# A change to a kernel

A Trainium2 kernel in Tile. Each change is traced through the code before it is run; then its result is given, and at the end why.

## The inputs

From the reference program:

~~~python
D_MODEL = 1024
BATCH = 1
SEQ = 512
DEPTH = 1
DEC_BATCH = 8
DEC_SEQ = 8
PAST_LEN = 4096
PAGE_SIZE = 128
N_MEM = 256
RW_HEAD = 64
RW_WIDTH = D_MODEL
RW_HEADS = RW_WIDTH // RW_HEAD
DECAY_LORA = 64
AAA_LORA = 64
RW_SHIFT = 3 * RW_WIDTH + DECAY_LORA + AAA_LORA
LRU_WIDTH = D_MODEL
LRU_BLOCKS = 16
LRU_BLOCK = LRU_WIDTH // LRU_BLOCKS
CONV_W = 4
LRU_C = 8.0
XA_HEADS = 4
XA_WIDTH = D_MODEL
XA_HEAD = XA_WIDTH // XA_HEADS
N_BRANCH = 3
IN_COLS = RW_SHIFT + RW_WIDTH + 2 * LRU_WIDTH + 2 * XA_WIDTH + N_BRANCH * D_MODEL
NORM_EPS = 1e-6
GN_EPS = 64e-5
L2_EPS = 1e-12
kernel_name = "rwkv7_rglru_xattn_gated_hybrid_step"
_first_inputs = setup_inputs
_narrow_inputs = setup_inputs
~~~

The reference program's inputs, by name, type and shape:

~~~text
x_prompt: float32 [1, 512, 1024]
x_sample: float32 [8, 8, 1024]
mem_prompt: float32 [1, 256, 1024]
state_rwkv: float32 [1, 8, 16, 64, 64]
state_shift: float32 [1, 8, 3200]
state_lru: float32 [1, 8, 1024]
state_conv: float32 [1, 8, 3, 1024]
cache_mem_k: float32 [1, 8, 256, 4, 256]
cache_mem_v: float32 [1, 8, 256, 4, 256]
g_norm: float32 [1, 1024]
w_in: float32 [1, 1024, 11392]
mu_shift: float32 [1, 3200]
w0: float32 [1, 1024]
w_decay: float32 [1, 64, 1024]
a0: float32 [1, 1024]
w_aaa: float32 [1, 64, 1024]
k_k: float32 [1, 1024]
k_a: float32 [1, 1024]
r_k: float32 [1, 16, 64]
gn_g: float32 [1, 1024]
gn_b: float32 [1, 1024]
conv_w: float32 [1, 4, 1024]
conv_b: float32 [1, 1024]
w_rg_a: float32 [1, 16, 64, 64]
b_rg_a: float32 [1, 1024]
w_rg_x: float32 [1, 16, 64, 64]
b_rg_x: float32 [1, 1024]
lru_lambda: float32 [1, 1024]
g_mem: float32 [1, 1024]
w_mem_kv: float32 [1, 1024, 2048]
w_br_a: float32 [1, 1024, 1024]
w_br_b: float32 [1, 1024, 1024]
w_br_c: float32 [1, 1024, 1024]
w_out: float32 [1, 1024, 1024]
g_final: float32 [1024]
~~~

## The kernel

This version passes the check below. Parts that the changes do not touch are left out, as marked.

~~~python
import math
from contextlib import ExitStack
import concourse.bass as bass
import concourse.tile as tile
from concourse import mybir
from concourse._compat import with_exitstack
from concourse.masks import make_identity
F32 = mybir.dt.float32
F32R = mybir.dt.float32r
I32 = mybir.dt.int32
AF = mybir.ActivationFunctionType
ALU = mybir.AluOpType
AX = mybir.AxisListType
PSUM = bass.MemoryType.PSUM
DRAM = bass.MemoryType.DRAM
P = 128
D = 1024
KC = 8
TP = 512
NB = 8
NS = 8
N = TP + NB * NS
HN = N // 2
C = 64
NCH = N // C
HD = 64
NM = 256
XH = 4
XD = 256
NORM_EPS = 1e-6
GN_EPS = 64e-5
L2_EPS = 1e-12
LDC = -0.5 * math.exp(-0.5)
C_U = 0
C_ZA = 3200
C_XB = 4224
C_ZB = 5248
C_Q = 6272
C_ZC = 7296
C_G = 8320
class Kern:
    def __init__(self, ctx, tc, ins, outs):
        self.ctx, self.tc, self.nc = ctx, tc, tc.nc
        self.i, self.o = ins, outs
        nc = self.nc
        self.cst = ctx.enter_context(tc.tile_pool(name="cst", bufs=1, reuse_waits="tile"))
        self.wp = ctx.enter_context(tc.tile_pool(name="wp", bufs=2, reuse_waits="tile"))
        self.psj = ctx.enter_context(tc.tile_pool(name="psj", bufs=2, space=PSUM))
        self.ps = ctx.enter_context(tc.tile_pool(name="ps", bufs=4, space=PSUM))
        self.dq = 0
    def dma(self, out, in_):
        self.nc.sync.dma_start(out, in_)
    def psb(self, name):
        return self.ps.tile([P, 512], F32, tag="ps1", name=name)
    def ps2(self, name):
        return self.psj.tile([P, 1024], F32, tag="psj", name=name)
    def rsqrt(self, pool, y, x, pn, n):
        nc = self.nc
        t = pool.tile([P, n], F32, tag=f"rsq{n}", name="rsq")
        ti = t.bitcast(I32)
        nc.vector.tensor_single_scalar(ti[:pn], x.bitcast(I32), 1, op=ALU.logical_shift_right)
        nc.vector.tensor_scalar(y.bitcast(I32), ti[:pn], -1, 0x5F3759DF, op0=ALU.mult, op1=ALU.add)
        nc.vector.tensor_scalar(x, x, -0.5, None, op0=ALU.mult)
        for _ in range(3):
            nc.vector.tensor_mul(t[:pn], y, y)
            nc.vector.tensor_mul(t[:pn], t[:pn], x)
            nc.vector.scalar_tensor_tensor(y, t[:pn], 1.5, y, op0=ALU.add, op1=ALU.mult)
    def constants(self):
        nc, cst = self.nc, self.cst
        self.ident = cst.tile([P, P], F32, name="ident")
        make_identity(nc, self.ident)
        self.maskc = cst.tile([P, P], F32, name="maskc")
        self.masks = cst.tile([P, P], F32, name="masks")
        with self.tc.tile_pool(name="ctmp", bufs=1, reuse_waits="tile") as tp:
            mb = tp.tile([P, P], F32, name="mb")
# ... lines 76 to 83 left out
            bm = tp.tile([P, 2, 8, 8], F32, name="bm")
            bm2 = tp.tile([P, 2, 8, 8], F32, name="bm2")
# ... lines 86 to 95 left out
            self.bmask = cst.tile([P, 8], F32, name="bmask")
            nc.gpsimd.tensor_copy(self.bmask, bm[:, 0, :, 0])
        self.bm4 = cst.tile([P, 4, 32], F32, name="bm4")
# ... lines 99 to 101 left out
        self.bones = cst.tile([P, P], F32R, name="bones")
# ... lines 103 to 105 left out
        self.bones2 = cst.tile([P, 2], F32, name="bones2")
# ... lines 107 to 109 left out
        self.smask = cst.tile([P, N], F32, name="smask")
# ... lines 111 to 113 left out
    def params(self, tp):
        nc, cst, i = self.nc, self.cst, self.i
        off, srcs = {}, {}
        first = ["g_mem", "g_norm"]
# ... lines 118 to 130 left out
        self.par = cst.tile([P, nt * P], F32, name="par")
        rows = [16] + [min(P, pos - t * P) for t in range(1, nt)]
        raws = [tp.tile([P, P], F32, name=f"praw{t}") for t in range(nt)]
# ... lines 134 to 141 left out
        def fetch(t):
            pt = self.psb(f"pt{t}")
            nc.tensor.transpose(pt[:, :rows[t]], raws[t][:rows[t], :], self.ident[:rows[t], :rows[t]])
            nc.vector.tensor_copy(self.par[:, t * P:t * P + rows[t]], pt[:, :rows[t]])
        self.off = off
        par = self.par
        def pv(nm, j=0, n=1):
            return par[:, off[nm] + j:off[nm] + j + n]
# ... lines 150 to 152 left out
    def derived(self):
        nc, cst, pv = self.nc, self.cst, self.pv
        def der(nm, n):
            return cst.tile([P, n], F32, name=nm)
        self.omu = der("omu", 25)
        nc.vector.tensor_scalar(self.omu, pv("mu_shift", 0, 25), -1.0, 1.0, op0=ALU.mult, op1=ALU.add)
        self.half = der("half", 40)
        for q, nm in enumerate(["w0", "a0", "k_a", "b_rg_a", "b_rg_x"]):
            nc.vector.tensor_scalar(self.half[:, 8 * q:8 * q + 8], pv(nm, 0, 8), 0.5, None, op0=ALU.mult)
        self.w0h, self.a0h, self.kah, self.bah, self.bxh = (self.half[:, 8 * q:8 * q + 8] for q in range(5))
        self.kac = der("kac", 8)
        nc.vector.tensor_scalar(self.kac, self.kah, -1.0, 1.0, op0=ALU.mult, op1=ALU.add)
        self.nkk = der("nkk", 8)
        nc.vector.tensor_scalar(self.nkk, pv("k_k", 0, 8), -1.0, None, op0=ALU.mult)
    def softplus(self):
        nc, pv = self.nc, self.pv
        self.c4 = self.cst.tile([P, 8], F32, name="c4")
        t1 = self.cst.tile([P, 8], F32, name="sp1")
        nc.scalar.activation(t1, pv("lru_lambda", 0, 8), AF.Abs)
        nc.scalar.activation(t1, t1, AF.Exp, scale=-1.0)
        nc.scalar.activation(t1, t1, AF.Ln, bias=1.0)
        nc.vector.tensor_scalar(self.c4, pv("lru_lambda", 0, 8), -1.0, 0.0, op0=ALU.mult, op1=ALU.max)
        nc.vector.tensor_add(self.c4, self.c4, t1)
        nc.vector.tensor_scalar(self.c4, self.c4, -4.0, None, op0=ALU.mult)
    def norm_load(self, tp, src, rows):
        nc = self.nc
        nt = len(src)
        ss = tp.tile([P, nt], F32, name="ss")
        nc.vector.memset(ss, 1.0)
        xs = []
        for t in range(nt):
            x = tp.tile([P, D], F32, name=f"x{t}")
            self.dma(x[:rows[t], :], src[t])
            xs.append(x)
        return xs, ss
    def norm_scale(self, tp, xs, ss, rows):
        nc = self.nc
        nt = len(xs)
        rs = tp.tile([P, nt], F32, name="rs")
        for t in range(nt):
            junk = tp.tile([P, D], F32, tag="junk", name="junk", bufs=1)
            nc.scalar.activation(junk[:rows[t], :], xs[t][:rows[t], :], AF.Square, accum_out=ss[:rows[t], t:t + 1])
        nc.vector.tensor_scalar(ss, ss, 1.0 / D, NORM_EPS, op0=ALU.mult, op1=ALU.add)
        self.rsqrt(tp, rs, ss, P, nt)
        for t in range(nt):
            r = rows[t]
            nc.vector.tensor_scalar(xs[t][:r, :], xs[t][:r, :], rs[:r, t:t + 1], None, op0=ALU.mult)
    def norm_t(self, xs, rows, gname, hi, lo, k):
        nc = self.nc
        tot = sum(rows)
        pt = self.ps2(f"pt{k}")
        c0 = 0
        for x, r in zip(xs, rows):
            nc.tensor.transpose(pt[:, c0:c0 + r], x[:r, k * P:(k + 1) * P], self.ident[:r, :r])
            c0 += r
        g = self.pv(gname, k)
        nc.scalar.activation(hi[:, k, :], pt[:, :tot], AF.Copy, scale=g)
        nc.vector.scalar_tensor_tensor(lo[:, k, :], pt[:, :tot], g, hi[:, k, :].bitcast(F32),
                                       op0=ALU.mult, op1=ALU.subtract)
    def weight(self, w, c0):
        nc = self.nc
        raw = self.wp.tile([P, KC, P], F32, tag="wraw", name="wraw")
        self.dma(raw, w[:, c0:c0 + P].rearrange("(k p) c -> p k c", p=P))
        hi = self.wp.tile([P, KC, P], F32R, tag="whi", name="whi")
        lo = self.wp.tile([P, KC, P], F32R, tag="wlo", name="wlo")
        nc.scalar.copy(hi, raw)
        nc.vector.tensor_sub(lo, raw, hi.bitcast(F32))
        return hi, lo
    def rows_out(self, src, dsts):
        nc = self.nc
        for c0, n, parts in dsts:
            pt = self.psb("ro")
            nc.tensor.transpose(pt[:n, :P], src[:, c0:c0 + n], self.ident)
            rb = self.cst.tile([P, P], F32, tag="rowbuf", name="rowbuf", bufs=2)
            nc.scalar.copy(rb[:n, :], pt[:n, :P])
            for r0, m, d in parts:
                self.dma(d, rb[r0:r0 + m, :])
class Unit:
    def __init__(self, w, c0, x, use, label):
        self.w, self.c0, self.x, self.use, self.label = w, c0, x, use, label
        self.wt = None
class Stream:
    def __init__(self, K):
        self.K = K
        self.first, self.fill = [], []
        self.cur = self.nxt = None
        self.k = 0
        self.done = set()
    def add(self, *units):
        self.first.extend(units)
    def add_fill(self, *units):
        self.fill.extend(units)
    def pick(self):
        if self.first:
            return self.first.pop(0)
        return self.fill.pop(0) if self.fill else None
    def load(self, u):
        if u is not None and u.wt is None:
            u.wt = self.K.weight(u.w, u.c0)
    def step(self):
        K = self.K
# ... lines 254 to 280 left out
        return True
    def go(self, n):
        for _ in range(n):
            if not self.step():
                return
    def until(self, label):
        while label not in self.done:
            assert self.step(), label
def token_ext(t, halo, n=NS):
    pr = t[:, 0:halo + TP]
    sm = t[:, halo + TP:halo + TP + NB * (halo + n)].rearrange("p (b s) -> p b s", s=halo + n)
    return pr, sm
def smp(t):
    return t[:, TP:N].rearrange("p (b s) -> p b s", s=NS)
XE = 3 + TP + NB * (3 + NS)
def spill_units(K, pool):
    nc, w = K.nc, K.i["w_in"][0]
    x = (K.xh, K.xl)
    def tile_():
        return pool.tile([P, XE], F32, tag="flt", name="flt", bufs=2)
    def gate(dst):
        def use(ps):
            t = tile_()[:, 0:N]
            nc.scalar.activation(t, ps, AF.Tanh, scale=0.5)
            K.dma(dst, t)
        return use
    def silu2(dst, src=None):
        def use(ps):
            t = tile_()[:, 0:N]
            nc.scalar.activation(t, ps, AF.Tanh, scale=0.5)
            nc.vector.scalar_tensor_tensor(t, t, 1.0, ps, op0=ALU.add, op1=ALU.mult)
            if src is not None:
                o = tile_()[:, 0:N]
                K.dma(o, src)
                nc.vector.scalar_tensor_tensor(t, t, 0.5, o, op0=ALU.mult, op1=ALU.mult)
            K.dma(dst, t)
        return use
    def conv_in(j):
        def use(ps):
            sc = K.par[:, K.off["state_conv"]:K.off["state_conv"] + 192].rearrange("p (b r j) -> p b r j", b=8, r=3)
            t = tile_()
            xp, xs = token_ext(t, 3)
            nc.gpsimd.memset(xp[:, 0:3], 0.0)
            nc.gpsimd.tensor_copy(xs[:, :, 0:3], sc[:, :, :, j])
            nc.scalar.copy(xp[:, 3:], ps[:, 0:TP])
            nc.scalar.copy(xs[:, :, 3:], smp(ps))
            K.dma(K.xbd[j], t)
        return use
    us = [Unit(w, C_G + D * b + P * j, x, gate(K.gd[b, j]), f"g{b}{j}") for b in (2, 0, 1) for j in range(KC)]
    us += [Unit(w, C_ZC + P * j, x, silu2(K.ocz[j], K.ocd[j]), f"zc{j}") for j in range(KC)]
    us += [Unit(w, C_XB + P * j, x, conv_in(j), f"xb{j}") for j in range(KC)]
    us += [Unit(w, C_ZB + P * j, x, silu2(K.zbd[j]), f"zb{j}") for j in range(KC)]
    return us
def branch_units(K, pool, b, w, oh, ol, place, out=None):
    nc = K.nc
    def mk(j):
        def use(pb):
            t = pool.tile([P, N], F32, tag="gtt", name="gtt", bufs=2)
            K.dma(t, K.gd[b, j])
            m = K.merged[:, j, :]
            if place == "first":
                nc.vector.scalar_tensor_tensor(m, t, 1.0, pb, op0=ALU.add, op1=ALU.mult)
                return
            nc.vector.scalar_tensor_tensor(t, t, 1.0, pb, op0=ALU.add, op1=ALU.mult)
            if place == "mid":
                nc.gpsimd.tensor_add(m, m, t)
            else:
                nc.vector.tensor_add(t, t, m)
                split(nc, out[0][:, j, :], out[1][:, j, :], t, 0.5)
        return Unit(w, P * j, (oh, ol), use, f"br{b}{j}")
    return [mk(j) for j in range(KC)]
def load_split(K, pool, src, oh, ol):
    nc = K.nc
    for k in range(KC):
        t = pool.tile([P, N], F32, tag="oxl", name="oxl", bufs=3)
        K.dma(t, src[k])
        split(nc, oh[:, k, :], ol[:, k, :], t)
def lru_phase(K, o2, then):
    nc, tc, i, pv = K.nc, K.tc, K.i, K.pv
    st = K.st
    lo_st = K.cst.tile([P, 9, 8], F32, name="lru_st")
    cv_st = K.cst.tile([P, 9, 3, 8], F32, name="conv_st")
    with tc.tile_pool(name="lru", bufs=2, reuse_waits="tile") as lp, tc.tile_pool(name="lruc", bufs=1, reuse_waits="tile") as lc:
        wbd = []
        for q, nm in enumerate(("w_rg_a", "w_rg_x")):
            w = lc.tile([P, KC, P], F32, name=f"wbd{q}")
# ... lines 367 to 371 left out
        AE = TP + NB * 9
# ... lines 373 to 375 left out
        def conv(j):
            xe = lp.tile([P, XE], F32, tag="xe", name="xe")
# ... lines 378 to 381 left out
            t = lp.tile([P, XE], F32, tag="cva", name="cva")
            M = XE - 3
# ... lines 384 to 387 left out
            xc = lp.tile([P, N], F32, tag="xc", name="xc")
# ... lines 389 to 392 left out
        def gates(j):
            if j % 4 == 0:
                args[j // 4] = lp.tile([P, 4, N], F32, tag="args", name="args", bufs=1)
# ... lines 396 to 398 left out
            for q, bh in enumerate((K.bah, K.bxh)):
# ... lines 400 to 403 left out
                g = lp.tile([P, N], F32, tag=f"g{q}", name=f"g{q}")
# ... lines 405 to 409 left out
            ae = lp.tile([P, AE], F32, tag="ae", name="ae", bufs=4)
# ... lines 411 to 414 left out
            th = lp.tile([P, AE], F32, tag="th", name="th")[:, 0:N]
# ... lines 416 to 418 left out
            gx = lp.tile([P, N], F32, tag="gx", name="gx", bufs=4)
            nc.vector.scalar_tensor_tensor(gx, gi, 1.0, xc, op0=ALU.add, op1=ALU.mult)
            keep[j] = (ae, gx)
        def scan(j):
            ar = args[j // 4][:, j % 4, :]
            ae, gx = keep[j]
            z2 = lp.tile([P, N], F32, tag="z2", name="z2")
            K.dma(z2, K.zbd[j])
            be = lp.tile([P, AE], F32, tag="th", name="be")
# ... lines 428 to 431 left out
            he = lp.tile([P, XE], F32, tag="cva", name="he")[:, 0:AE]
            nc.vector.tensor_tensor_scan(he, ae, be, 0.0, op0=ALU.mult, op1=ALU.add)
            hp_, hs_ = token_ext(he, 0, 9)
            nc.gpsimd.tensor_copy(lo_st[:, 0, j:j + 1], hp_[:, TP - 1:TP])
            nc.gpsimd.tensor_copy(lo_st[:, 1:9, j:j + 1], hs_[:, :, 8:9])
            o = lp.tile([P, N], F32, tag="g0", name="lo")
            nc.vector.scalar_tensor_tensor(o[:, 0:TP], hp_, 0.5, z2[:, 0:TP], op0=ALU.mult, op1=ALU.mult)
            nc.vector.scalar_tensor_tensor(smp(o), hs_[:, :, 1:9], 0.5, smp(z2), op0=ALU.mult, op1=ALU.mult)
            split(nc, ohl[0][:, j, :], ohl[1][:, j, :], o)
        for j in range(KC):
            conv(j)
            st.go(8 if j < 4 else 4)
            gates(j)
            if j == 0:
                then()
            st.go(8 if j < 4 else 4)
            if j % 4 == 3:
                if j == 3:
                    st.until("br27")
                    ohl = [o2.tile([P, KC, N], F32R, tag=tag, name=tag) for tag in ("oh", "ol")]
                a = args[j // 4]
                nc.scalar.activation(a, a, AF.Sqrt)
                for jj in range(j - 3, j + 1):
                    scan(jj)
                    st.go(3)
    lf = lo_st.rearrange("p a b -> p (a b)")
    K.rows_out(lf, [(0, 72, [(0, 8, K.o["lru_p"].rearrange("a b (j c) -> (a b j) c", c=P)),
# ... lines 459 to 463 left out
    return ohl
def split(nc, hi, lo, src, scale=None):
    if scale is None:
        nc.scalar.copy(hi, src)
        nc.vector.tensor_sub(lo, src, hi.bitcast(F32))
    else:
        nc.scalar.activation(hi, src, AF.Copy, scale=scale)
        nc.vector.scalar_tensor_tensor(lo, src, scale, hi.bitcast(F32), op0=ALU.mult, op1=ALU.subtract)
def memory(K, mh, ml, pool):
    nc, i = K.nc, K.i
    w = i["w_mem_kv"][0]
    nats = {}
    kh, kl = (pool.tile([P, KC, NM], F32R, name=n) for n in ("kh", "kl"))
    vh, vl = (pool.tile([P, 2, D], F32R, name=n) for n in ("vh", "vl"))
    def mk(cb):
        def use(ps):
            kv, c4 = cb // 8, cb % 4
            sb = pool.tile([P, NM], F32, tag="mkv", name="mkv", bufs=2)
            nc.vector.tensor_copy(sb, ps)
            if kv == 0:
                split(nc, kh[:, cb, :], kl[:, cb, :], sb)
            if c4 == 0:
                for mt in range(2):
                    nats[mt] = K.psb("kvn")
            for mt in range(2):
                nc.tensor.transpose(nats[mt][:, P * c4:P * c4 + P], sb[:, P * mt:P * mt + P], K.ident)
            if c4 == 3:
                cc = 512 * (cb % 8 // 4)
                dst = K.o["mem_k_p" if kv == 0 else "mem_v_p"][0, 0].rearrange("m h d -> m (h d)")
                for mt in range(2):
                    nat = pool.tile([P, 512], F32, tag="nat", name="nat", bufs=2)
                    nc.scalar.copy(nat, nats[mt])
                    K.dma(dst[mt * P:(mt + 1) * P, cc:cc + 512], nat)
                    if kv == 1:
                        split(nc, vh[:, mt, cc:cc + 512], vl[:, mt, cc:cc + 512], nat)
        return Unit(w, P * cb, (mh, ml), use, f"kv{cb}")
    return [mk(cb) for cb in range(16)], (kh, kl, vh, vl)
def softmax(K, pool, ps, bufs):
    nc = K.nc
    SC = XD ** -0.5
    mx = pool.tile([P, 4], F32, tag="mx", name="mx", bufs=4)
    nc.vector.tensor_reduce(mx[:, 0:1], ps, axis=AX.X, op=ALU.max)
    nc.vector.tensor_scalar(mx[:, 1:2], mx[:, 0:1], -SC, None, op0=ALU.mult)
    pr = pool.tile([P, NM], F32, tag="pr", name="pr", bufs=bufs)
    nc.scalar.activation(pr, ps, AF.Exp, bias=mx[:, 1:2], scale=SC, accum_out=mx[:, 2:3])
    nc.vector.reciprocal(mx[:, 3:4], mx[:, 2:3])
    nc.vector.tensor_scalar(pr, pr, mx[:, 3:4], None, op0=ALU.mult)
    return pr
def attention(K, xa, xp, kv, more):
    nc, i, st = K.nc, K.i, K.st
    kh, kl, vh, vl = kv
    qs = xa.tile([P, KC, NB * NS], F32, name="qs")
    qp, prs, pT = {}, {}, {}
    def q_unit(j):
        def use(ps):
            h, dc = j // 2, j % 2
            if dc == 0:
                qp[h] = [xa.tile([P, 2, TP], F32R, tag=t, name=t, bufs=2) for t in ("qh", "ql")]
            split(nc, qp[h][0][:, dc, :], qp[h][1][:, dc, :], ps[:, 0:TP])
            nc.scalar.copy(qs[:, j, :], ps[:, TP:N])
        return Unit(i["w_in"][0], C_Q + P * j, (K.xh, K.xl), use, f"q{j}")
    st.add(*[q_unit(j) for j in range(KC)])
    def p_scores(h, n):
        qh, ql = qp[h]
        prs[h] = []
        for tt in range(4):
            ps = K.psb(f"s{h}{tt}")
            for dc in range(2):
                for q, (a, b) in enumerate(((qh, kh), (qh, kl), (ql, kh))):
                    nc.tensor.matmul(ps[:, :NM], a[:, dc, tt * P:(tt + 1) * P], b[:, 2 * h + dc, :],
                                     start=(dc == 0 and q == 0), stop=(dc == 1 and q == 2))
            prs[h].append(softmax(K, xp, ps[:, :NM], 4))
            st.go(n)
    def p_trans(h):
        pth = xp.tile([P, 2, TP], F32R, tag="pth", name="pth")
        ptl = xp.tile([P, 2, TP], F32R, tag="ptl", name="ptl")
        for mt in range(2):
            pt = K.psb(f"pt{h}{mt}")
            for tt in range(4):
                nc.tensor.transpose(pt[:, tt * P:(tt + 1) * P], prs[h][tt][:, mt * P:(mt + 1) * P], K.ident)
            split(nc, pth[:, mt, :], ptl[:, mt, :], pt)
        pT[h] = (pth, ptl)
    def p_out(h):
        pth, ptl = pT[h]
        for dc in range(2):
            po = K.psb(f"o{h}{dc}")
            cc = XD * h + P * dc
            for mt in range(2):
                for q, (a, b) in enumerate(((vh, pth), (vh, ptl), (vl, pth))):
                    nc.tensor.matmul(po, a[:, mt, cc:cc + P], b[:, mt, :],
                                     start=(mt == 0 and q == 0), stop=(mt == 1 and q == 2))
            ob = xp.tile([P, TP], F32, tag="ob", name="ob")
            nc.scalar.copy(ob, po)
            K.dma(K.ocd[2 * h + dc, :, 0:TP], ob)
    psS, psO, pts, qz = {}, {}, {}, {}
    def expand(eng, out, src, n):
        eng.tensor_mul(out, src.unsqueeze(2).to_broadcast([P, n, 4, 32]), K.bm4.unsqueeze(1).to_broadcast([P, n, 4, 32]))
    def rows(src, b, mt):
        t = xp.tile([P, D], F32, tag="kn", name="kn", bufs=5)
        K.dma(t, i[src][0, b, P * mt:P * mt + P].rearrange("p h d -> p (h d)"))
        return t
    def s_keys(g, b):
        if b == 0:
            qz[g] = xp.tile([P, KC, 4, 32], F32, tag="qz", name="qz")
            expand(nc.gpsimd, qz[g], qs[:, :, 32 * g:32 * g + 32], KC)
            psS[g] = K.psb(f"sS{g}")
        kt = xp.tile([P, KC, NM], F32, tag="kt", name="kt", bufs=2)
        for mt in range(2):
            kn = rows("cache_mem_k", 4 * g + b, mt)
            for c in range(2):
                pt = K.psb("skt")
                for u in range(4):
                    nc.tensor.transpose(pt[:, u * P:(u + 1) * P], kn[:, (4 * c + u) * P:(4 * c + u + 1) * P], K.ident)
                dst = kt[:, 4 * c:4 * c + 4, P * mt:P * mt + P]
                src = pt.rearrange("p (a b) -> p a b", b=P)
                if c == 0:
                    nc.scalar.copy(dst, src)
                else:
                    nc.vector.tensor_copy(dst, src)
        for dc in range(2):
            for h in range(XH):
                nc.tensor.matmul(psS[g][32 * h:32 * h + 32, :NM], qz[g][:, 2 * h + dc, b, :], kt[:, 2 * h + dc, :],
                                 start=(b == 0 and dc == 0), stop=(b == 3 and dc == 1), tile_position=(0, 32 * h))
    def s_soft(g):
        pr = softmax(K, xp, psS[g][:, :NM], 4)
        st.go(2)
        pt = K.psb("spt")
        for mt in range(2):
            nc.tensor.transpose(pt[:, mt * P:(mt + 1) * P], pr[:, mt * P:(mt + 1) * P], K.ident)
        pts[g] = xp.tile([P, 2 * XH, 4, 32], F32, tag="pts", name="pts")
        for mt in range(2):
            expand(nc.vector, pts[g][:, XH * mt:XH * mt + XH], pt[:, mt * P:(mt + 1) * P].rearrange("p (h c) -> p h c", c=32), XH)
    def s_values(g, b):
        if b == 0:
            psO[g] = K.psb(f"sO{g}")
        for mt in range(2):
            vn = rows("cache_mem_v", 4 * g + b, mt)
            for h in range(XH):
                nc.tensor.matmul(psO[g][32 * h:32 * h + 32, :XD], pts[g][:, XH * mt + h, b, :], vn[:, XD * h:XD * h + XD],
                                 start=(b == 0 and mt == 0), stop=(b == 3 and mt == 1), tile_position=(0, 32 * h))
    def s_out(g):
        on = xp.tile([P, XD], F32, tag="on", name="on")
        nc.scalar.copy(on, psO[g][:, :XD])
        os_ = xp.tile([P, KC, 32], F32, tag="os", name="os")
        for dc in range(2):
            po = K.psb("sot")
            nc.tensor.transpose(po[:, :P], on[:, dc * P:(dc + 1) * P], K.ident)
            nc.scalar.copy(os_.rearrange("p (h dc) t -> p h dc t", dc=2)[:, :, dc, :], po[:, :P].rearrange("p (h t) -> p h t", t=32))
        K.dma(K.ocd[:, :, TP + 32 * g:TP + 32 * g + 32].rearrange("a p t -> p a t"), os_)
    for h in range(XH):
        st.until(f"q{2 * h + 1}")
        if h == XH - 1:
            st.add_fill(*more)
        p_scores(h, 1)
        st.go(2)
        p_trans(h)
        st.go(3)
        p_out(h)
    for g in range(2):
        for b in range(4):
            s_keys(g, b)
            st.go(3)
        s_soft(g)
        for b in range(4):
            st.go(3)
            s_values(g, b)
        s_out(g)
def rwkv_phase(K):
    nc, tc, i, pv, st = K.nc, K.tc, K.i, K.pv, K.st
    G = 2
    NG = KC // G
    H2 = 2 * NCH
    NQ = 2 * G * H2
    with ExitStack() as es:
        rc = es.enter_context(tc.tile_pool(name="rc", bufs=1, reuse_waits="tile"))
        rg = es.enter_context(tc.tile_pool(name="rg", bufs=G, reuse_waits="tile"))
        rt = es.enter_context(tc.tile_pool(name="rt", bufs=G, reuse_waits="tile"))
        dr = es.enter_context(tc.tile_pool(name="dr", bufs=2, space=DRAM))
        UE = 1 + TP + NB * 9
        PE_ = 8 * 65 + NB * 9
        shst = rc.tile([P, 9, 25], F32, name="shst")
        ue = [rc.tile([P, UE], F32, name=f"ue{q}") for q in range(2)]
        pe2 = rc.tile([P, G, PE_], F32, name="pe")
        pe = [pe2[:, q, :] for q in range(G)]
        rsv = [rc.tile([P, NCH, 2], F32, name=f"rsv{q}") for q in range(G)]
        on2 = rc.tile([P, G, 5, P], F32, name="onat")
        onat = [on2[:, q] for q in range(G)]
        sbd = [rc.tile([P, G, P], F32, name=f"sbd{r}") for r in range(2)]
        sbs = rc.tile([P, NB, P], F32, name="sbs")
# ... lines 653 to 661 left out
        xwh = rc.tile([P, N], F32R, name="xwh")
        xwl = rc.tile([P, N], F32R, name="xwl")
# ... lines 664 to 667 left out
        def u_unit(j, tag, after=None):
            def use(ps):
                dst_full = rt.tile([P, N + C if tag == "v" else N], F32, tag=tag or "k", name=tag or "xwa")
                dst = dst_full[:, 0:N]
                us[j] = dst
                if tag == "v":
                    vp[j] = vt = dst_full
                    nc.gpsimd.memset(vt[:, N:N + C], 0.0)
                e = ue[cnt[0] % 2]
                cnt[0] += 1
                ep, es_ = token_ext(e, 1)
                nc.scalar.copy(ep[:, 1:], ps[:, 0:TP])
                nc.scalar.copy(es_[:, :, 1:], smp(ps))
                s0 = K.par[:, K.off["state_shift"]:K.off["state_shift"] + 200].rearrange("p (b j) -> p b j", j=25)
                nc.gpsimd.tensor_copy(es_[:, :, 0:1], s0[:, :, j:j + 1])
                nc.gpsimd.tensor_copy(shst[:, 0, j:j + 1], ep[:, TP:TP + 1])
                nc.gpsimd.tensor_copy(shst[:, 1:9, j:j + 1], es_[:, :, NS:NS + 1])
                nc.scalar.activation(dst, ps, AF.Copy, scale=K.omu[:, j:j + 1])
                mu = pv("mu_shift", j)
                nc.vector.scalar_tensor_tensor(dst[:, 0:TP], ep[:, 0:TP], mu, dst[:, 0:TP], op0=ALU.mult, op1=ALU.add)
                nc.vector.scalar_tensor_tensor(smp(dst), es_[:, :, 0:NS], mu, smp(dst), op0=ALU.mult, op1=ALU.add)
                if tag is None:
                    nc.scalar.activation(dst[0:64, :], dst[0:64, :], AF.Tanh)
                    split(nc, xwh, xwl, dst)
            return Unit(w_in, C_U + P * j, x, use, f"u{j}")
        def group_units(g):
            out = []
            for tag, base in (("k", 8), ("r", 0), ("v", 16)):
                for p in range(G * g, G * g + G):
                    out.append(u_unit(base + p, tag))
            return out
        def chk(t):
            return t.rearrange("p (c t) -> p c t", t=C)
        class Pair:
            pass
        def prep_a(o):
            p, q = o.p, o.q
            o.k, o.r, o.v, o.vp = us[8 + p], us[p], us[16 + p], vp[16 + p]
            tw = rt.tile([P, N], F32, tag="tw", name="tw")
            ta = rt.tile([P, N], F32, tag="ta", name="ta")
            wl = rt.tile([P, P], F32, tag="wl", name="wl")
            for lo_, nm in ((0, "w_decay"), (64, "w_aaa")):
                K.dma(wl[lo_:lo_ + 64, :], i[nm][0][:, P * p:P * p + P])
            wlh = rt.tile([P, P], F32R, tag="wlh", name="wlh")
            wll = rt.tile([P, P], F32R, tag="wll", name="wll")
            split(nc, wlh, wll, wl)
            for lo_, dst, bias in ((0, tw, K.w0h), (64, ta, K.a0h)):
                for s in range(2):
                    pl = K.psb("lora")[:, 0:HN]
                    cs = slice(HN * s, HN * s + HN)
                    for n3, (a, b) in enumerate(((wlh, xwh), (wlh, xwl), (wll, xwh))):
                        nc.tensor.matmul(pl, a[lo_:lo_ + 64, :], b[lo_:lo_ + 64, cs], start=(n3 == 0), stop=(n3 == 2))
                    nc.scalar.activation(dst[:, cs], pl, AF.Tanh, bias=bias[:, p:p + 1], scale=0.5)
            nc.gpsimd.tensor_scalar(tw, tw, LDC, LDC, op0=ALU.mult, op1=ALU.add)
            lc = rt.tile([P, N], F32, tag="lc", name="lc")
            nc.vector.tensor_tensor_scan(lc, K.smask, tw, 0.0, op0=ALU.mult, op1=ALU.add)
            Pe = pe[q]
            o.Pp = Pe[:, 0:520].rearrange("p (c t) -> p c t", t=65)
            o.Ps = Pe[:, 520:592].rearrange("p (c t) -> p c t", t=9)
            nc.scalar.activation(o.Pp[:, :, 1:], lc[:, 0:TP].rearrange("p (c t) -> p c t", t=C), AF.Exp)
            nc.scalar.activation(o.Ps[:, :, 1:], smp(lc), AF.Exp)
            nc.scalar.activation(tw, lc, AF.Exp, scale=-1.0)
            nc.scalar.activation(lc, o.k, AF.Copy, scale=K.nkk[:, p:p + 1])
            sq = rt.tile([P, N], F32, tag="sq", name="sq")
            nc.scalar.activation(sq, lc, AF.Square)
            o.pinv, o.zn, o.ta, o.sq = tw, lc, ta, sq
        def prep_b(o):
            p, q = o.p, o.q
            pr_ = K.psb("rs")
            for c in range(NCH):
                nc.tensor.matmul(pr_[64:128, 2 * c:2 * c + 2], o.sq[:, C * c:C * c + C], K.bones2, start=True, stop=True)
            rvf = rsv[q][64:128].rearrange("p c h -> p (c h)")
            nc.vector.tensor_scalar(rvf, pr_[64:128, 0:18], -2.0, -2.0 * L2_EPS, op0=ALU.mult, op1=ALU.add)
            nc.vector.reciprocal(rvf, rvf)
            BK = o.BK = rg.tile([P, NCH, 2, C], F32, tag="BK", name="BK")
            ZR = o.ZR = rg.tile([P, NCH, 2, C], F32, tag="ZR", name="ZR")
            zn, ta, sq = o.zn, o.ta, o.sq
            nc.vector.tensor_mul(ZR[:, 0:8, 0, :], chk(zn)[:, 0:8, :], o.Pp[:, :, 0:C])
            nc.vector.tensor_mul(ZR[:, 8, 0, :].rearrange("p (b s) -> p b s", s=NS), smp(zn), o.Ps[:, :, 0:NS])
            nc.gpsimd.tensor_mul(ZR[:, 0:8, 1, :], chk(o.r)[:, 0:8, :], o.Pp[:, :, 1:])
            nc.gpsimd.tensor_mul(ZR[:, 8, 1, :].rearrange("p (b s) -> p b s", s=NS), smp(o.r), o.Ps[:, :, 1:])
            nc.vector.scalar_tensor_tensor(sq, ta, 1.0, zn, op0=ALU.add, op1=ALU.mult)
            nc.vector.tensor_mul(BK[:, :, 1, :], chk(sq), chk(o.pinv))
            nc.scalar.activation(ta, ta, AF.Identity, scale=K.kah[:, p:p + 1], bias=K.kac[:, p:p + 1])
            nc.vector.tensor_mul(o.k, o.k, ta)
            nc.gpsimd.tensor_mul(BK[:, :, 0, :], chk(o.k), chk(o.pinv))
            nc.gpsimd.tensor_mul(ta, o.r, o.k)
            o.bon = rg.tile([P, N], F32, tag="bon", name="bon")
        def bonus(o):
            hi = rt.tile([P, N], F32R, tag="tw", name="bonh")
            lo = rt.tile([P, N], F32R, tag="lc", name="bonl")
            split(nc, hi, lo, o.ta, pv("r_k", o.p))
            for s in range(2):
                cs = slice(HN * s, HN * s + HN)
                pb = K.psb("bon")[:, 0:HN]
                nc.tensor.matmul(pb, K.bones, hi[:, cs], start=True, stop=False)
                nc.tensor.matmul(pb, K.bones, lo[:, cs], start=False, stop=True)
                nc.vector.tensor_mul(o.bon[:, cs], pb, o.v[:, cs])
        def prep_c(o):
            q, BK, ZR = o.q, o.BK, o.ZR
            rv = rsv[q]
            UV = o.UV = UV2[0][:, q]
            BKn = o.BKn = rg.tile([P, NCH, P], F32, tag="BKn", name="BKn")
# ... lines 771 to 786 left out
            M1 = o.M1 = rg.tile([P, H2, P], F32, tag="M1", name="M1")
# ... lines 788 to 799 left out
        def invert(prs):
            d1 = dr.tile([NQ, 32, 32], F32, tag="d1", name="d1")
# ... lines 802 to 806 left out
            X = rg.tile([P, NCH, 2, C], F32, tag="BK", name="X").rearrange("p a b c -> p (a b c)")
            Xf = X[0:NQ, 0:1024]
            X = Xf.rearrange("p (a b) -> p a b", b=32)
            K.dma(X, d1)
            tmp = rt.tile([P, N], F32, tag="sq", name="Xt")[0:NQ, 0:256]
# ... lines 812 to 818 left out
            XT = rg.tile([P, NCH, 2, C], F32, tag="BK", name="XT").rearrange("p a b c -> p (a b c)")
            XT = XT[0:G * H2, 0:1024].rearrange("p (a b) -> p a b", b=32)
            nc.vector.tensor_copy(XT, X[0:G * H2].rearrange("p a b -> p b a"))
            d2 = dr.tile([NQ, 32, 32], F32, tag="d2", name="d2")
            d3 = dr.tile([G * H2, 32, 32], F32, tag="d3", name="d3")
            K.dma(d3, XT)
            K.dma(d2, X)
            for o in prs:
                o.xz = rt.tile([P, 640], F32, tag="xz", name="xz")[:, 0:32 * H2].rearrange("p (a b) -> p a b", b=32)
                K.dma(o.xz[64:96], d3[o.q * H2:(o.q + 1) * H2].rearrange("q s t -> s q t"))
                for blk in (1, 0):
                    q0 = (blk * G + o.q) * H2
                    K.dma(o.M1[64 + 32 * blk:96 + 32 * blk, :, 32 * blk:32 * blk + 32],
                          d2[q0:q0 + H2].rearrange("q s t -> s q t"))
        def invert2(prs):
            for g0 in (0, 9):
                for o in prs:
                    pz = K.psb("z1")
                    for g in range(g0, g0 + 9):
                        nc.tensor.matmul(pz[96:128, 32 * (g - g0):32 * (g - g0) + 32], o.M1[64:96, g, 32:64],
                                         o.xz[64:96, g, :], start=True, stop=True, tile_position=(64, 96))
                    nc.scalar.copy(o.xz[96:128, g0:g0 + 9, :].rearrange("p a b -> p (a b)"), pz[96:128, 0:288])
                for o in prs:
                    pw = K.psb("w12")
                    for g in range(g0, g0 + 9):
                        nc.tensor.matmul(pw[64:96, 32 * (g - g0):32 * (g - g0) + 32], o.xz[96:128, g, :],
                                         o.M1[96:128, g, 32:64], start=True, stop=True, tile_position=(96, 64))
                    nc.scalar.copy(o.M1[64:96, g0:g0 + 9, 32:64], pw[64:96, 0:288].rearrange("p (a b) -> p a b", b=32))
        def solve(os, c, inter):
# ... lines 848 to 855 left out
            rh = rt.tile([P, G * P], F32, tag="rh", name="rh", bufs=1)
# ... lines 857 to 865 left out
        def outs(os, c, inter):
# ... lines 867 to 876 left out
            nc.scalar.copy(on2[ob:ob + 64, q:q + m, c // 2, :],
                           pO[ob:ob + 64, 0:P * m].rearrange("p (n v) -> p n v", v=P))
        def chain(os, c):
            cur, nxt = sbd[(c + 1) % 2], sbd[c % 2]
            def inter(o, out, w):
                if c == 0:
                    return True
                nc.tensor.matmul(out, o.ZR[:, c, w, :], cur[:, o.q, :], start=True, stop=False, skip_group_check=True,
                                 tile_position=(0, out.base_partition()))
                return False
            if c > 0:
                nc.gpsimd.tensor_mul(nxt, cur, pe2[:, :, 65 * c + C:65 * c + C + 1].to_broadcast([P, G, P]))
            solve(os, c, inter)
            pS = K.psb("dS")
            for o in os:
                for h in range(2):
                    hs = slice(C * h, C * h + C)
                    nc.tensor.matmul(pS[hs, C * o.q:C * o.q + C], o.BKn[:, c, hs], o.UV[:, c, hs], start=True, stop=True,
                                     tile_position=(0, 64 * h))
            pS3 = pS[:, 0:G * C].rearrange("p (q v) -> p q v", v=C)
            for h in range(2):
                a = slice(64 * h, 64 * h + 64)
                if c == 0:
                    nc.vector.tensor_copy(nxt[a, :, a], pS3[a])
                else:
                    nc.vector.tensor_add(nxt[a, :, a], pS3[a], nxt[a, :, a])
            outs(os, c, inter)
            for o in os:
                o.cur = nxt[:, o.q, :]
        def state_out(o):
            pt = K.psb("Sf")
            nc.tensor.transpose(pt[:, 0:P], o.cur, K.ident)
            sf = rt.tile([P, P], F32, tag="wl", name="sf")
            nc.scalar.copy(sf, pt[:, 0:P])
            for h in range(2):
                K.dma(K.o["rwkv_p"][0, 0, 2 * o.p + h], sf[64 * h:64 * h + 64, 64 * h:64 * h + 64])
        def big(name):
            return rg.tile([P, NCH, 2, C], F32, tag="BK", name=name).rearrange("p a b c -> p (a b c)")[:, 0:NB * P].rearrange(
                "p (b c) -> p b c", c=P)
        def sample_a(o):
# ... lines 917 to 927 left out
            s1 = o.s1 = rt.tile([P, NB, 64], F32, tag="s1", name="s1", bufs=1)
            nc.vector.tensor_copy(s1.rearrange("p b v -> p (b v)"), pt)
            nc.gpsimd.tensor_mul(s1, s1, o.Ps[:, :, 8:9].to_broadcast([P, NB, 64]))
            o.zx = zx = rt.tile([P, N], F32, tag="sq", name="zx")[:, 0:512].rearrange("p (w g b t) -> p w g b t", w=2, g=2, b=4)
# ... lines 932 to 935 left out
            def inter8(o, out, w):
                cb = out.base_partition()
                for b4 in range(4):
                    for g in range(2):
                        nc.tensor.matmul(out[32 * g:32 * g + 32], o.zx[:, w, g, b4, :], sbs[:, 4 * g + b4, :], start=(b4 == 0),
                                         stop=False, skip_group_check=True, tile_position=(0, cb + 32 * g))
                return False
# ... lines 943 to 947 left out
        def sample_c(o):
# ... lines 949 to 957 left out
            for b2 in range(4):
                nc.tensor.transpose(po[:, P * b2:P * b2 + P], s1[:, 2 * b2:2 * b2 + 2, :].rearrange("p a b -> p (a b)"), K.ident)
            nc.scalar.copy(so.rearrange("p b c -> p (b c)"), po)
            for h in range(2):
                dst = K.o["rwkv_s"][0, :, 2 * o.p + h].rearrange("(a two) v k -> two v a k", two=2)
                for b2 in range(2):
                    K.dma(dst[b2], so[64 * b2:64 * b2 + 64, :, 64 * h:64 * h + 64])
        def gn_a(o):
            On = onat[o.q]
            stt = rt.tile([P, 30], F32, tag="gst", name="gst")
# ... lines 968 to 971 left out
            og2 = rt.tile([P, 640], F32, tag="xz", name="og2").rearrange("p (a b) -> p a b", b=64)
# ... lines 973 to 977 left out
        def gn_b(o):
            On = onat[o.q]
            oT = rt.tile([P, 640], F32, tag="xz", name="oT")[:, 0:N]
# ... lines 981 to 989 left out
            nc.gpsimd.tensor_add(oT, oT, o.bon)
            st.until(f"za{o.p}")
            nc.vector.scalar_tensor_tensor(oT, oT, 0.5, za[o.p], op0=ALU.mult, op1=ALU.mult)
            K.dma(K.oad[o.p], oT)
        za = {}
        UV2 = [None]
        def za_unit(p):
            def use(ps):
                t = rt.tile([P, N], F32, tag="tza", name="tza")
                nc.scalar.activation(t, ps, AF.Tanh, scale=0.5)
                nc.vector.scalar_tensor_tensor(t, t, 1.0, ps, op0=ALU.add, op1=ALU.mult)
                za[p] = t
            return Unit(w_in, C_ZA + P * p, x, use, f"za{p}")
        st.add(u_unit(24, None))
        st.add(*group_units(0))
        def pairs(g):
            prs = []
            for q in range(G):
                o = Pair()
                o.p, o.q, o.cur = G * g + q, q, None
                prs.append(o)
            for o in prs:
                st.until(f"u{16 + o.p}")
            return prs
        prs = pairs(0)
        for o in prs:
            prep_a(o)
            st.go(4)
        for g in range(NG):
            print('FILL group',g,len(st.fill),len(st.first))
            for o in prs:
                prep_b(o)
                st.go(6)
            UV2[0] = rg.tile([P, G, NCH, P], F32, tag="UV", name="UV", bufs=1)
            for o in prs:
                prep_c(o)
                st.go(3)
            invert(prs)
            for o in prs:
                bonus(o)
            st.go(45)
            invert2(prs)
            if g + 1 < NG:
                st.add(*group_units(g + 1))
            print('FILL chain',g,len(st.fill),len(st.first))
            for c in range(8):
                chain(prs, c)
                st.go(6)
                if c in (1, 4):
                    sample_a(prs[c // 4])
                if c in (2, 5):
                    sample_b(prs[c // 4])
                if c in (3, 6):
                    sample_c(prs[c // 4])
            st.add(*[za_unit(o.p) for o in prs])
            nxt = pairs(g + 1) if g + 1 < NG else []
            for o in prs:
                state_out(o)
                gn_a(o)
            for o in nxt:
                prep_a(o)
                st.go(4)
            for o in prs:
                gn_b(o)
            prs = nxt
        ss = K.o["shift_s"].rearrange("a b (j c) -> (a b j) c", c=P)
        K.rows_out(shst.rearrange("p a b -> p (a b)"),
                   [(0, 125, [(0, 25, K.o["shift_p"].rearrange("a b (j c) -> (a b j) c", c=P)), (25, 100, ss[0:100])]),
                    (125, 100, [(0, 100, ss[100:200])])])
def final(K, mh, ml, fp):
    nc, tc, i = K.nc, K.tc, K.i
    w = i["w_out"][0]
    W = 256
    NW = D // W
    rows = [P] * 4 + [64]
    ss = fp.tile([P, 5, NW + 2], F32, name="fss")
    for p in range(NW):
        c0 = W * p
        wh = fp.tile([P, KC, W], F32R, tag="woh", name="woh", bufs=2)
        wl = fp.tile([P, KC, W], F32R, tag="wol", name="wol", bufs=2)
        for cq in range(2):
            raw = K.wp.tile([P, KC, P], F32, tag="wraw", name="wraw")
            cs = slice(P * cq, P * cq + P)
            K.dma(raw, w[:, c0 + P * cq:c0 + P * cq + P].rearrange("(k p) c -> p k c", p=P))
            nc.scalar.copy(wh[:, :, cs], raw)
            nc.vector.tensor_sub(wl[:, :, cs], raw, wh[:, :, cs].bitcast(F32))
        for t in range(5):
# ... lines 1077 to 1084 left out
            junk = fp.tile([P, W], F32, tag="fj", name="fj", bufs=2)
            nc.scalar.activation(junk[:r, :], x, AF.Square, accum_out=ss[:r, t, p:p + 1])
            nc.gpsimd.tensor_mul(x, x, K.gf[:r, c0:c0 + W])
            if p == NW - 1:
                sa, sb = ss[:r, t, NW:NW + 1], ss[:r, t, NW + 1:NW + 2]
                nc.vector.tensor_reduce(sa, ss[:r, t, 0:NW], axis=AX.X, op=ALU.add)
                nc.vector.tensor_scalar(sa, sa, 1.0 / D, NORM_EPS, op0=ALU.mult, op1=ALU.add)
                K.rsqrt(fp, sb, sa, r, 1)
                y = K.xr[t][:r, :]
                nc.scalar.activation(y, y, AF.Copy, scale=sb)
# ... lines 1095 to 1097 left out
def hybrid_step(ctx: ExitStack, tc: tile.TileContext, ins, outs):
    nc = tc.nc
    K = Kern(ctx, tc, ins, outs)
    st = K.st = Stream(K)
    def pool(stack, name, bufs=1, **kw):
        return stack.enter_context(tc.tile_pool(name=name, bufs=bufs, reuse_waits="tile", **kw))
    dp = ctx.enter_context(tc.tile_pool(name="dsc", bufs=1, space=DRAM))
    K.oad = dp.tile([KC, P, N], F32, name="oad")
    K.ocd = dp.tile([KC, P, N], F32, name="ocd")
    K.ocz = dp.tile([KC, P, N], F32, name="ocz")
    K.gd = dp.tile([3, KC, P, N], F32, name="gd")
    K.xbd = dp.tile([KC, P, XE], F32, name="xbd")
    K.zbd = dp.tile([KC, P, N], F32, name="zbd")
    xstack = ExitStack()
    xa = pool(xstack, "xt", side="right")
    K.xh = xa.tile([P, KC, N], F32R, name="xh")
    K.xl = xa.tile([P, KC, N], F32R, name="xl")
    K.constants()
    fp = pool(ctx, "flp")
    with ExitStack() as es:
        mp = pool(es, "mem")
        mem, xp = ins["mem_prompt"][0], ins["x_prompt"][0]
        rm, rx = [P] * 2, [P] * 4 + [64]
        with ExitStack() as e2:
            npl = pool(e2, "nrm")
            npx = pool(e2, "nrx")
            mx, ms = K.norm_load(npl, [mem[0:128], mem[128:256]], rm)
            K.params(pool(e2, "praw"))
            xx, xss = K.norm_load(npx, [xp[t * P:(t + 1) * P, :] for t in range(4)] +
                                  [ins["x_sample"].rearrange("b s d -> (b s) d")], rx)
            mh = mp.tile([P, KC, NM], F32R, name="mh")
            ml = mp.tile([P, KC, NM], F32R, name="ml")
            K.norm_scale(npl, mx, ms, rm)
            for k in range(KC):
                K.norm_t(mx, rm, "g_mem", mh, ml, k)
            units, kv = memory(K, mh, ml, mp)
            st.add(*units)
            K.norm_scale(npx, xx, xss, rx)
            st.go(32)
            K.fetch()
            K.derived()
            for k in range(KC):
                K.norm_t(xx, rx, "g_norm", K.xh, K.xl, k)
                st.go(8)
        attention(K, mp, pool(es, "xs"), kv, spill_units(K, fp))
    K.softplus()
    rwkv_phase(K)
    for j in range(KC):
        st.until(f"zc{j}")
    print('FILL end',len(st.fill),len(st.first))
    K.merged = pool(ctx, "mg").tile([P, KC, N], F32, name="merged")
    o2 = pool(ctx, "o2", bufs=2)
    def operand():
        return [o2.tile([P, KC, N], F32R, tag=tag, name=tag) for tag in ("oh", "ol")]
    oc, oa = operand(), operand()
    load_split(K, o2, K.ocz, *oc)
    for j in range(KC):
        st.until(f"zb{j}")
    xstack.close()
    st.add(*branch_units(K, o2, 2, ins["w_br_c"][0], *oc, "first"))
    st.add(*branch_units(K, o2, 0, ins["w_br_a"][0], *oa, "mid"))
    ob = lru_phase(K, o2, lambda: load_split(K, o2, K.oad, *oa))
    st.until("br07")
    mhl = operand()
    st.add(*branch_units(K, o2, 1, ins["w_br_b"][0], *ob, "last", mhl))
    with ExitStack() as es:
        fp = pool(es, "fin")
        K.xr = [fp.tile([P, D], F32, name=f"xr{t}") for t in range(5)]
        for t in range(4):
            K.dma(K.xr[t], ins["x_prompt"][0, t * P:(t + 1) * P, :])
        K.dma(K.xr[4][0:64], ins["x_sample"].rearrange("b s d -> (b s) d"))
        K.gf = fp.tile([P, D], F32, name="gf")
        K.dma(K.gf, ins["g_final"].unsqueeze(0).to_broadcast([P, D]))
        st.until("br17")
        final(K, *mhl, fp)
_INS = ["x_prompt", "x_sample", "mem_prompt", "state_rwkv", "state_shift", "state_lru", "state_conv", "cache_mem_k",
        "cache_mem_v", "g_norm", "w_in", "mu_shift", "w0", "w_decay", "a0", "w_aaa", "k_k", "k_a", "r_k", "gn_g", "gn_b",
        "conv_w", "conv_b", "w_rg_a", "b_rg_a", "w_rg_x", "b_rg_x", "lru_lambda", "g_mem", "w_mem_kv", "w_br_a", "w_br_b",
        "w_br_c", "w_out", "g_final"]
_OUTS = [("y_prompt", (1, 512, 1024)), ("y_sample", (8, 8, 1024)), ("rwkv_p", (1, 1, 16, 64, 64)),
# ... lines 1178 to 1180 left out
def kernel(**inputs):
# ... lines 1182 to 1188 left out
    for name in _INS:
        a = _np.ascontiguousarray(inputs[name])
        arrays[f"in_{name}"] = a
        ins[name] = nc.dram_tensor(f"in_{name}", a.shape, _mybir.dt.from_np(a.dtype), kind="ExternalInput").ap()
    for name, shape in _OUTS:
        outs[name] = nc.dram_tensor(f"out_{name}", shape, _mybir.dt.float32, kind="ExternalOutput").ap()
# ... lines 1195 to 1199 left out
~~~

## The check

Each version is built for the chip and then run in the instruction-level simulator with its race detector on. The run must end, and the outputs must be finite and agree with the reference within bounds. A version can fail by a data race, a semaphore race, a deadlock, NaN or inf, wrong values, a read of memory that it has not written, or a refusal by the build. The simulator fills memory that was never written with NaN and refuses most reads of bytes that still belong to an earlier tile. Tile gives a tile its slot at its first write; tiles of one tag take their slots in the order in which the code first writes them, while other ready work may be reordered; a deadlock over slots is found when the kernel is built. The race detector takes semaphore waits and drains, with what follows from them, as order. Queue order serves between TensorE's matmuls and transposes, except in the row-tile case below; on another engine it does not order a compute instruction's write after an earlier compute instruction's read, whatever the distance. It also counts as data races, when nothing orders them, two engines on one PSUM bank and 32-partition quadrant, reads included; two matmuls from different row tiles of one tiling mode into one bank and quadrant; and two Pool instructions in which different Q7 cores both read or both write the same 16 partitions, the cores being counted from each operand's start partition. A wait on an engine's compute instruction covers its earlier compute instructions. Most reads of SBUF or PSUM bytes last written under another tensor's name are refused, padding included.

## Change 1, to the kernel above

~~~diff
--- before.py
+++ after.py
@@ -509,22 +509,20 @@
     nc.vector.reciprocal(mx[:, 3:4], mx[:, 2:3])
     nc.vector.tensor_scalar(pr, pr, mx[:, 3:4], None, op0=ALU.mult)
     return pr
-def attention(K, xa, xp, kv, more):
+def attention(K, xa, xp, kv, v_units, more):
     nc, i, st = K.nc, K.i, K.st
     kh, kl, vh, vl = kv
     qs = xa.tile([P, KC, NB * NS], F32, name="qs")
-    qp, prs, pT = {}, {}, {}
+    qf = xa.tile([P, KC, TP], F32, name="qf")
+    prs, pT = {}, {}
     def q_unit(j):
         def use(ps):
-            h, dc = j // 2, j % 2
-            if dc == 0:
-                qp[h] = [xa.tile([P, 2, TP], F32R, tag=t, name=t, bufs=2) for t in ("qh", "ql")]
-            split(nc, qp[h][0][:, dc, :], qp[h][1][:, dc, :], ps[:, 0:TP])
             nc.scalar.copy(qs[:, j, :], ps[:, TP:N])
+            nc.scalar.copy(qf[:, j, :], ps[:, 0:TP])
         return Unit(i["w_in"][0], C_Q + P * j, (K.xh, K.xl), use, f"q{j}")
-    st.add(*[q_unit(j) for j in range(KC)])
     def p_scores(h, n):
-        qh, ql = qp[h]
+        qh, ql = (xp.tile([P, 2, TP], F32R, tag=t, name=t) for t in ("qh", "ql"))
+        split(nc, qh, ql, qf[:, 2 * h:2 * h + 2, :])
         prs[h] = []
         for tt in range(4):
             ps = K.psb(f"s{h}{tt}")
@@ -559,7 +557,7 @@
     def expand(eng, out, src, n):
         eng.tensor_mul(out, src.unsqueeze(2).to_broadcast([P, n, 4, 32]), K.bm4.unsqueeze(1).to_broadcast([P, n, 4, 32]))
     def rows(src, b, mt):
-        t = xp.tile([P, D], F32, tag="kn", name="kn", bufs=5)
+        t = xp.tile([P, D], F32, tag="kn", name="kn", bufs=3)
         K.dma(t, i[src][0, b, P * mt:P * mt + P].rearrange("p h d -> p (h d)"))
         return t
     def s_keys(g, b):
@@ -610,24 +608,48 @@
             nc.tensor.transpose(po[:, :P], on[:, dc * P:(dc + 1) * P], K.ident)
             nc.scalar.copy(os_.rearrange("p (h dc) t -> p h dc t", dc=2)[:, :, dc, :], po[:, :P].rearrange("p (h t) -> p h t", t=32))
         K.dma(K.ocd[:, :, TP + 32 * g:TP + 32 * g + 32].rearrange("a p t -> p a t"), os_)
-    for h in range(XH):
-        st.until(f"q{2 * h + 1}")
-        if h == XH - 1:
-            st.add_fill(*more)
-        p_scores(h, 1)
-        st.go(2)
-        p_trans(h)
-        st.go(3)
-        p_out(h)
-    for g in range(2):
-        for b in range(4):
-            s_keys(g, b)
-            st.go(3)
-        s_soft(g)
-        for b in range(4):
-            st.go(3)
-            s_values(g, b)
-        s_out(g)
+    st.add(*[q_unit(j) for j in range(KC)])
+    st.add(*v_units)
+    st.add_fill(*more)
+    st.until(f"q{KC - 1}")
+    for b in range(4):
+        s_keys(0, b)
+        st.go(6)
+    s_soft(0)
+    p_scores(0, 2)
+    st.go(4)
+    s_values(0, 0)
+    st.go(4)
+    p_trans(0)
+    st.until("kv15")
+    s_values(0, 1)
+    p_out(0)
+    p_scores(1, 0)
+    s_values(0, 2)
+    st.go(1)
+    p_trans(1)
+    s_values(0, 3)
+    p_out(1)
+    s_out(0)
+    s_keys(1, 0)
+    p_scores(2, 0)
+    s_keys(1, 1)
+    st.go(1)
+    p_trans(2)
+    s_keys(1, 2)
+    p_out(2)
+    s_keys(1, 3)
+    s_soft(1)
+    p_scores(3, 0)
+    s_values(1, 0)
+    st.go(1)
+    p_trans(3)
+    s_values(1, 1)
+    p_out(3)
+    for b in (2, 3):
+        st.go(1)
+        s_values(1, b)
+    s_out(1)
 def rwkv_phase(K):
     nc, tc, i, pv, st = K.nc, K.tc, K.i, K.pv, K.st
     G = 2
@@ -1131,15 +1153,15 @@
             for k in range(KC):
                 K.norm_t(mx, rm, "g_mem", mh, ml, k)
             units, kv = memory(K, mh, ml, mp)
-            st.add(*units)
+            st.add(*units[0:8])
             K.norm_scale(npx, xx, xss, rx)
-            st.go(32)
+            st.go(24)
             K.fetch()
             K.derived()
             for k in range(KC):
                 K.norm_t(xx, rx, "g_norm", K.xh, K.xl, k)
-                st.go(8)
-        attention(K, mp, pool(es, "xs"), kv, spill_units(K, fp))
+                st.go(5)
+        attention(K, mp, pool(es, "xs"), kv, units[8:], spill_units(K, fp))
     K.softplus()
     rwkv_phase(K)
     for j in range(KC):
~~~

### Trace

1. The diff in order.
- `attention` takes `v_units`. It adds `qf` in `xa` (pool `mem`), `[P, 8, 512]` F32.
- `q_unit` copies `ps[:, 0:TP]` to `qf` and no longer creates `qh`/`ql` or splits.
- `p_scores` creates `qh`, `ql` in `xp` (pool `xs`, bufs 1) and splits `qf[:, 2h:2h+2, :]`.
- Tag `kn` goes from 5 slots to 3.
- The driver is rewritten: sample and prompt work are interleaved, and the fill is added at the start.
- `hybrid_step` adds only `units[0:8]`, runs `go(24)` and 8 × `go(5)`, and passes `units[8:]` on.

2. Space, in bytes per partition. In `mem`, two tags × 2 slots × 2·512·4 = 16384 leave, and `qf` brings 8·512·4 = 16384. In `xs`, `qh` and `ql` bring 2 × 4096 = 8192, and `kn` loses 2 × 4096 = 8192. Both pools keep their size, and every number is a multiple of 32.

3. New operands. `nc.scalar.copy(qf[:, j, :], ps[:, 0:TP])` is ScalarE reading PSUM and writing SBUF fp32, both `[128, 512]`. In the split, `hi`, `lo` and `src` are all `[128, 2, 512]` in SBUF. ScalarE writes `qh`, VectorE writes `ql` from `qf` and `qh.bitcast(F32)`. That is the form `split(nc, xwh, xwl, dst)` uses on whole tiles. The values are those the old split took from PSUM, since the intermediate copy stays in fp32. The matmuls index `a[:, dc, ...]` with dc 0 and 1, as before.

4. Who writes `qf` and `qs` before their first read? `st.until(f"q{KC - 1}")` comes before `s_keys(0, 0)` (which reads `qs`) and before `p_scores(0, 2)` (which reads `qf`). The units leave `first` by `pop(0)`, so q0..q7 precede it, each filling its own `j`. Every element is written, and each only once, so no overwrite follows a read.

5. Keys and values. `kh`/`kl` come from kv0..kv7, which sit ahead of q0 in `first`, so q7 being done implies them. `vh`/`vl` come from kv8..kv15. Their first reader is `p_out(0)`, after `st.until("kv15")`. `s_values(0, 0)` runs earlier, but reads `pts[0]` and `vn` from the cache, neither of which a kv unit writes. The `nats` groups survive the cut of the list: kv8 has c4 = 0 and creates fresh tiles.

6. Step counts. The body of `step` is left out. With KC = 8 chunks per unit, 24 + 40 = 64 steps is exactly eight units. If a unit takes another number of steps, `until` still drives the rest before the reads of steps 4 and 5. Can the stream run empty before the q units arrive? `go` returns when `step` is false, and the passing kernel also empties its stream at `st.until("br07")` before adding more, so refilling an emptied stream is an exercised path.

7. PSUM tag `ps1`, 4 slots. Could four tiles be held while a fifth is needed? Slots come from whatever is free: `psS[g]` already outlives 16 `skt` tiles. Counted by hand with eight steps per unit:
- In `go(24)` kv0..kv2 finish and `nats` holds 2. `K.fetch` takes one `pt` at a time, evacuated by `tensor_copy`, so 3 are in use.
- After q7, `s_keys(0, 0)` holds `psS[0]`. The first `go(6)` ends at step 6, and the second passes step 8, so kv8 opens two `nats`. Held: 3, and `skt` cycles through the fourth, each read by a copy that needs no other `ps1` slot.
- `s_soft(0)`: steps 25 and 26. The softmax readers of `psS[0]` come first, `spt` takes the free slot.
- `p_scores(0, 2)`: steps 27 to 34. At 32 kv11 evacuates its `nats`.
- `go(4)` reaches 38, then `s_values(0, 0)` opens `psO[0]`. `go(4)` reaches 42, and at 40 kv12 opens two `nats`. Held: 3. `p_trans(0)` uses one tile per `mt`, each split out before the next.
- `until("kv15")` frees the `nats`. From there one long-lived tile (`psO[0]`, `psS[1]` or `psO[1]`) stands beside one short-lived one.
A different step count leaves the ceiling at `nats` 2 + one of `psS`/`psO` + one short tile = 4, because `psS[g]` is read before `psO[g]` is opened, and `psO[0]` is read by `s_out(0)` before `s_keys(1, 0)`. No cycle arises.

8. Tag `psj`, 2 slots. `go(5)` now leaves a unit half accumulated while `norm_t` takes a tile. That makes 2 in use, and the `norm_t` tile is released by its own two readers. Banks differ, so the unit's accumulation bits are untouched: per the Trainium skill's PSUM page, `first_mm` clears only the bank and quadrants it writes.

9. Single-slot tags of `xs`.
- `qh`/`ql`: each `p_scores(h)` finishes all reads before the next creates its pair.
- `pth`/`ptl`: the order is trans 0, out 0, trans 1, out 1, trans 2, out 2, trans 3, out 3, with no overlap.
- `qz`: the last reader is `s_keys(0, 3)`, before `s_keys(1, 0)`.
- `pts`: `s_values(0, 3)` precedes `s_soft(1)`.
No tile waits for a slot whose owner is read later.

10. Tag `pr`, 4 slots. `p_scores(h)` fills all four until `p_trans(h)`. Does a fifth softmax land in between? `s_soft(0)` precedes `p_scores(0)` and its `pr` is read by the `spt` transposes there. `s_soft(1)` lies after `p_trans(2)` and before `p_scores(3)`. `p_scores(1)` follows `p_trans(0)`, and `p_scores(2)` follows `p_trans(1)`. Closed by the call order.

11. `kn` with 3 slots: each tile is loaded, then read by transposes or matmuls in the same loop trip, so at most one must live. `kt` keeps 2 for the same pattern.

12. Fill added early. The zc units read `K.ocd[j]`, which attention writes. Could one be emitted before those writes? `fill` begins with 24 gate units, 192 steps. After kv15 the driver spends 1 + 1 + 2 + 1 + 1 + 1 = 7 steps, so a unit or two is touched, and zc0 comes after `s_out(1)`. `conv_in` reads `K.par`, filled by `K.fetch` before attention. Less fill is consumed here, so more remains later; `until("zc{j}")` and `until("zb{j}")` still complete it before `ocz`, `zbd`, `gd` and `xbd` are read and before `xstack.close()`.

13. Accumulation groups split in time: `psO[0]` starts at b 0, mt 0 and stops at b 3, mt 1, with kv, prompt and `p_out` matmuls between. Each of those owns another bank, and every row tile of the group starts at row 0 (`tile_position=(0, 32 * h)`). TensorE order within the bank is enough. The readers in `s_out` follow the stop matmul and get a tracked dependency.

14. Pools. `v_units` use `mh`, `ml`, `mkv` and `nat` from `mem`, open until attention has returned, and kv15 is driven inside. Nothing in them touches `nrm` or `nrx`, already closed.

15. Weighing. No fault was found. The riskiest new access is the value read in `p_out(0)`, closed by `st.until("kv15")`; next is the `ps1` peak of four, closed by the order of `s_soft` and `s_out`. What remains uncertain is the unprinted `step`. The forecast is that the version passes.

Verdict before the run: it passes the check (chance of passing: 87 in 100).

### Result

The version passed the check.

## Why change 1 passed

A near version deadlocked:

~~~text
DeadlockException: Deadlock detected!
Tile kn_1732 (needed by I-1733, InstDMACopy from kernel.py::52) is waiting for a slot of tag 'kn' (without tag= or offset=, a tile's tag is its name) of pool 'xs' (bufs=3); all of that tag's slots are held by kn_1571, kn_1577, kn_1726.
Tile pr_1535 (needed by I-1536, InstActivation from kernel.py::508) is waiting for a slot of tag 'pr' (without tag= or offset=, a tile's tag is its name) of pool 'xs' (bufs=4); all of that tag's slots are held by pr_1441, pr_1468, pr_1488, pr_1508.
[cut]
~~~

From that version to this one:

~~~diff
--- before.py
+++ after.py
@@ -616,6 +616,6 @@
         s_keys(0, b)
         st.go(6)
+    s_soft(0)
     p_scores(0, 2)
-    s_soft(0)
     st.go(4)
     s_values(0, 0)
@@ -1039,4 +1039,5 @@
             st.go(4)
         for g in range(NG):
+            print('FILL group',g,len(st.fill),len(st.first))
             for o in prs:
                 prep_b(o)
@@ -1053,4 +1054,5 @@
             if g + 1 < NG:
                 st.add(*group_units(g + 1))
+            print('FILL chain',g,len(st.fill),len(st.first))
             for c in range(8):
                 chain(prs, c)
@@ -1165,4 +1167,5 @@
     for j in range(KC):
         st.until(f"zc{j}")
+    print('FILL end',len(st.fill),len(st.first))
     K.merged = pool(ctx, "mg").tile([P, KC, N], F32, name="merged")
     o2 = pool(ctx, "o2", bufs=2)
~~~

The place most easily broken is tag `pr` of pool `xs`, with `bufs=4`. `p_scores(0, 2)` calls `softmax` four times and keeps all four tiles in `prs[0]` until `p_trans(0)` transposes them. `s_soft(0)` needs a `pr` of its own.

Here `s_soft(0)` stands before `p_scores(0, 2)`. Its `pr` is read by the `spt` transposes inside `s_soft`, so its slot can be released before a fifth `pr` is needed.

The near version called `s_soft(0)` after `p_scores(0, 2)`. Its message shows `pr_1535` waiting while `pr_1441`, `pr_1468`, `pr_1488` and `pr_1508` hold every slot; these are likely the four of `prs[0]`. Their readers in `p_trans(0)` write `ps1` tiles that come after the `spt` tile. Tiles of one tag are first written in code order, and `spt` needs the waiting `pr`, so the cycle closes.

The `kn_1732` wait is likely downstream: `s_values` holds its `kn` tiles until `pts[0]` exists, and that comes from `spt`.

The deciding rule, slots given at first write and in code order per tag, comes from the check's stated rules. The message confirms the full tag.

On a chip. No chip run of this version is shown, and a pass in the simulator leaves that open.

The trace in hindsight. The forecast was right. Step 10 decided it: it counted four `pr` slots, asked for a fifth softmax between `p_scores(h)` and `p_trans(h)`, and closed this for both `s_soft` calls by call order. The near version's deadlock is that very case. No printed line contradicts a step.

Step 15 named the `p_out(0)` read and the `ps1` peak as the riskiest places rather than `pr`. The step counts in steps 6, 7 and 12 and the `psj` use in step 8 rested on the left-out body of `step`. The pass settles that the build finds no slot cycle in `ps1`, `psj`, `kn` or the single-slot tags, and that refilling the stream works here.

To carry over. When a change interleaves two users of one pool tag, count the tiles that one user keeps for a later reader, and check that no other first write of that tag falls between them and that reader. If one does and the tag is full, check whether the later reader's own output tile must follow something that needs the waiting tile.
